# A change to a kernel

A Trainium2 kernel in raw Bass. Each change is traced through the code before it is run; then its result is given, and at the end why.

## The inputs

From the reference program:

~~~python
D_MODEL = 1024
BATCH = 1
SEQ = 512
DEPTH = 1
N_META = 16
CHUNK = 128
PAD = CHUNK - N_META
RET_HEADS = 4
RET_DK = D_MODEL // RET_HEADS
RET_DV = 2 * RET_DK
SB_HEADS = D_MODEL // 64
SB_DH = 64
D_FF = -(-8 * D_MODEL // (3 * 256)) * 256
ROPE_BASE = 10000.0
NORM_EPS = 1e-6
GN_EPS = 1e-5
PROJ_SPLIT = (
    RET_HEADS * RET_DK,
    RET_HEADS * RET_DK,
    RET_HEADS * RET_DV,
    RET_HEADS * RET_DV,
    SB_HEADS * SB_DH,
    SB_HEADS * SB_DH,
    SB_HEADS * SB_DH,
    D_MODEL,
    D_MODEL,
)
PROJ_WIDTH = sum(PROJ_SPLIT)
HEAD_DIM = 64
MIX_WIDTH = D_MODEL
W_A = MIX_WIDTH // 2
W_B = MIX_WIDTH - W_A
N_HEADS_A = W_A // HEAD_DIM
N_HEADS_B = W_B // HEAD_DIM
CONV_A_WIDTH = 3
CONV_B_WIDTH = 31
IN_PROJ_WIDTH = 3 * W_A + 2 * W_B
D_FF_2 = ((8 * D_MODEL // 3 + 255) // 256) * 256
RMS_EPS = 1e-6
LN_EPS = 1e-5
_drawn_inputs = setup_inputs
def setup_inputs(seed=0):
    out = dict(first_inputs(seed))
    for name, value in second_inputs(seed + 1).items():
        if name != "x":
            out[name + "_2"] = value
    return out
def setup_inputs(seed=0):
    import zlib
    import numpy as np
    out = dict(_drawn_inputs(seed))
    spreads = {}
    factors = {'norm_mix_post': 2.669,
     'norm_ffn_pre': 2.716,
     'norm_ffn_post': 12.965,
     'conv_b_bias_2': 43.416,
     'ln_b_gain_2': 155.24,
     'ln_b_bias_2': 200.0,
     'pre_mix_norm_2': 4.566,
     'post_mix_norm_2': 15.38,
     'pre_ffn_norm_2': 3.675,
     'post_ffn_norm_2': 17.784,
     'meta_tokens_2': 2.678}
    for name, (base, spread) in spreads.items():
        noise = np.random.default_rng([zlib.crc32(name.encode()), seed]).standard_normal(out[name].shape)
        drawn = base * np.exp(spread * noise) if base else spread * noise
        out[name] = __import__('jax').numpy.asarray(drawn.astype(out[name].dtype))
    for name, factor in factors.items():
        out[name] = (out[name] * factor).astype(out[name].dtype)
    return out
~~~

## The kernel

This version passes the check below. Parts that the changes do not touch are left out, as marked.

~~~python
from contextlib import ExitStack
import numpy as np
import concourse.bass as bass
from concourse import mybir
F32 = mybir.dt.float32
F32R = mybir.dt.float32r
ACT = mybir.ActivationFunctionType
ALU = mybir.AluOpType
P = 128
D = 1024
DT = D // P
SEQ = 512
META = 16
# ... lines 14 to 17 left out
UNIT = 2048
# ... lines 19 to 68 left out
START, N_UNITS, N_STRIPS = plan()
ADDED = (START["conv_b"][0] + 2, START["w_out2_b"][0] + 1)
N_ADDED = ADDED[1] - ADDED[0]
TOKENS = (slice(0, HALF - META), slice(HALF - META, SEQ))
COLUMNS = ((META, HALF), (HALF, FULL))
# ... lines 74 to 76 left out
class Early:
    def __init__(self, n):
        self.n, self.first = n, HALVED[n]
        earlier = [f for m, f in HALVED.items() if m < n]
        self.order = len(earlier)
# ... lines 82 to 85 left out
    def add(self, k):
# ... lines 87 to 93 left out
class Place:
    def __init__(self, phase, i=0, per_u=0, per_s=0, depth=2, first=0):
        assert per_u % 2 == 0 and per_s % depth == 0
        self.depth = depth
        self.first = first
        self.phase = phase
        self.u0, self.s0 = START[phase]
        self.i, self.per_u, self.per_s = i, per_u, per_s
    def unit(self, j):
        return self.u0 + j - self.per_u * self.first + self.per_u * self.i
    def ring(self, j):
        return (self.u0 + j) % 2
    def loads(self, j):
        return (self.u0 + j) // 2 + 1 - (self.per_u // 2) * self.first + (self.per_u // 2) * self.i
    def strip(self, j):
        return self.s0 + j - self.per_s * self.first + self.per_s * self.i
    def four(self):
        assert self.s0 % 4 == 0
        return Place(self.phase, self.i, self.per_u, self.per_s, 4, self.first)
    def eight(self):
        return Place(self.phase, self.i, self.per_u, self.per_s, 8, self.first)
    def bank(self, j):
        if self.depth == 8:
            return (j + 4) % 8
        return (self.s0 + j) % self.depth * max(1, 4 // self.depth)
# ... lines 119 to 123 left out
    def at(self, name, i=0):
# ... lines 125 to 130 left out
def build(nc, units, xfm, meta2, consts, dec, vecs, out):
# ... lines 132 to 140 left out
    acc = sb("acc", [P, DT, SEQ])
    w_raw = [sb(f"w_raw{n}", [P, UNIT]) for n in range(2)]
    w_hi = [sb(f"w_hi{n}", [P, UNIT], F32R) for n in range(2)]
    w_lo = [sb(f"w_lo{n}", [P, UNIT], F32R) for n in range(2)]
    ones = sb("ones", [P, P])
    vec = sb("vec", [P, VEC_COLS])
    psum = ctx.enter_context(nc.psum_tensor("psum", [P, 8, 512], F32))
# ... lines 148 to 210 left out
    std = sb("std", [P, FULL])
    sq = sb("sq", [P, 2, FULL])
    normed = sb("normed", [P, 2, FULL])
# ... lines 214 to 238 left out
    w_loaded = [sem("w_loaded0"), sem("w_loaded1")]
    w_hi_ready = sem("w_hi_ready")
    w_lo_ready = sem("w_lo_ready")
    w_neg_ready = sem("w_neg_ready")
    w_lo_added = [sem("w_lo_added0"), sem("w_lo_added1")]
    strip_done = sem("strip_done")
    strip_free = sem("strip_free")
# ... lines 246 to 255 left out
    std_ready = sem("std_ready")
# ... lines 257 to 259 left out
    post_done = sem("post_done")
# ... lines 261 to 265 left out
    std_half = sem("std_half")
    scaled_half = sem("scaled_half")
    post_half = sem("post_half")
# ... lines 269 to 309 left out
    c_act = Steps(sem("c_act"), ["y_hi0", "y_hi1", "y_hi2", "y_hi3", "zsq0", "zsq1", "zsq2", "zsq3", "ln", "std",
# ... lines 311 to 341 left out
    def as_f32(ap):
        return ap.bitcast(F32)
    def scaled(n):
        return DT * (n - (n > 2) - (n > 6))
    def g_col(name, k):
        o = VEC[name] + k
        return vec[:, o:o + 1]
# ... lines 349 to 357 left out
    def _(sync):
# ... lines 359 to 365 left out
        sync.dma_start(w_raw[0][:, :], units[0, :, :]).then_inc(w_loaded[0], 16)
        constant(acc[:, 0:2, :].rearrange("p a b -> p (a b)")[:, 0:N_CMAT * P], 1)
        sync.dma_start(w_raw[1][:, :], units[1, :, :]).then_inc(w_loaded[1], 16)
        constant(rot[:, :, :].rearrange("p a b -> p (a b)"), 0)
        def load(u, slot, less):
            sync.wait_ge(w_hi_ready, u - 1)
            if type(u) is int and added(u - 2):
                sync.wait_ge(*lo_added(u - 2))
            else:
                sync.wait_ge(w_lo_ready, u - 1 - less)
            sync.dma_start(w_raw[slot][:, :], units[bass.ds(u, 1), :, :].rearrange("a p c -> (a p) c"))\
                .then_inc(w_loaded[slot], 16)
# ... lines 378 to 381 left out
        def loads(first, last, less=0):
            n = (last - first) // 2
            if last <= first:
                return
            def body(i):
                for slot in range(2):
                    load(first + 2 * i + slot, (first + slot) % 2, less)
            loop(sync, n, body)
            if (last - first) % 2:
                load(last - 1, (last - 1) % 2, less)
        loads(2, START["head0"][0] + 2)
        sync.wait_ge(strip_free, START["head0"][1])
        load_decay(0)
        loads(START["head0"][0] + 2, START["heads"][0] + 6)
# ... lines 396 to 406 stand in the diff
            a, b = COLUMNS[part]
            sync.dma_start(out.rearrange("p (a b) -> p a b", a=DT)[:, k:k + n, TOKENS[part]], h[:, k:k + n, a:b])\
                .then_inc(stored, 16)
        for n in range(2):
            sync.wait_ge(post_half, DT * Early(7).order + 4 * n + 4)
            store(4 * n, 4, 0)
        for n in range(4):
            sync.wait_ge(post_done, 3 * DT + 2 * n + 2)
            store(2 * n, 2, 1)
        sync.wait_ge(stored, 16 * 6)
    @block.gpsimd
    def _(pool):
        nc.gpsimd.memset(ones[:, :], 1.0).then_inc(ones_ready, 1)
        pool.wait_ge(x_lo_ready, DT)
        for r in range(2):
            other = slice(SB_DH * (1 - r), SB_DH * (2 - r))
            for n, x in enumerate((K_hi, K_lo)):
                if r or n:
                    pool.wait_ge(keys_padded, 2 * r + n)
                nc.gpsimd.memset(as_f32(x[other, :, r, :]), 0.0).then_inc(keys_padded, 1)
        for n, x in enumerate((VM_hi[MROWS:P, :, :], VM_lo[MROWS:P, :, :], m_hi[MROWS:P, :], m_lo[MROWS:P, :])):
            pool.wait_ge(keys_padded, 4 + n)
            nc.gpsimd.memset(as_f32(x), 0.0).then_inc(keys_padded, 1)
        pool.wait_ge(keys_padded, 8)
        pool.wait_ge(cmat_ready, 1)
        nc.gpsimd.memset(acc[:, :, :], 0.0).then_inc(memset_done, 1)
        pool.wait_ge(strip_free, START["head0"][1])
        nc.gpsimd.memset(ret[:, :, :], 0.0).then_inc(ret_zero, 1)
        for x in (RVM_hi, RVM_lo, SM_hi, SM_lo):
            nc.gpsimd.memset(as_f32(x[:, :]), 0.0).then_inc(ret_zero, 1)
        for n in range(2):
            if n:
                for u in range(*ADDED):
                    pool.wait_ge(w_neg_ready, u - ADDED[0] + 1)
                    pool.dma_start(as_f32(w_lo[u % 2][:, :]), w_raw[u % 2][:, :], accum_op=ALU.add)\
                        .then_inc(w_lo_added[u % 2], 16)
            pool.wait_ge(post_done, (2 * n + 1) * DT)
            nc.gpsimd.memset(acc[:, :, :], 0.0).then_inc(acc_zero, 1)
    @block.tensor
    def _(pe):
        def mm3(dst, w2, x2, first, last, sig=None):
            nc.tensor.matmul(dst, w2[0], x2[0], start=first, stop=False, skip_group_check=True)
# ... lines 449 to 452 left out
        def weights_ready(at, j):
            u = at.unit(j)
            if added(u):
                pe.wait_ge(w_hi_ready, u + 1)
                pe.wait_ge(*lo_added(u))
            else:
                pe.wait_ge(w_lo_ready, u + 1 - (N_ADDED if at.u0 + j >= ADDED[1] else 0))
        def take(at, s, after_wide=None):
            if after_wide is not None and after_wide < 3:
                pe.wait_ge(strip_free, at.strip(s) - (1, 2, 2)[after_wide])
            elif not (type(at.strip(s)) is int and at.strip(s) < at.depth):
                pe.wait_ge(strip_free, at.strip(s) + 1 - at.depth)
        def unit(at, j, s, kind, width, x, cs=None, ready=None, after_wide=False, together=2):
            weights_ready(at, j)
            w = [ring3(r[at.ring(j)], kind) for r in (w_hi, w_lo)]
            tiles = {"P": 8, "R": 4, "D": 2}[kind]
            cs = range(STRIPS[kind]) if cs is None else cs
            groups = [cs[:together]] + [[c] for c in cs[together:]] if ready else [[c] for c in cs]
            halves = [(0, HALF), (HALF, FULL)] if width == FULL else [(META, FULL)]
            for group in groups:
                for c in group:
                    take(at, s + c, c if after_wide else None)
                for k in range(tiles):
                    if ready and group is groups[0]:
                        pe.wait_ge(*ready(k))
                    for c in group:
                        for n, (a, b) in enumerate(halves):
                            end = k == tiles - 1 and n == len(halves) - 1
                            mm3(psum[:, at.bank(s + c) + n, 0:b - a], [y[:, k, c * P:(c + 1) * P] for y in w],
                                x(k, a, b), k == 0, k == tiles - 1, (strip_done, 1) if end else None)
        def counted(sem, before):
            return lambda k: (sem, before + k + 1)
# ... lines 485 to 488 left out
        def sums(n, width, ks=range(DT)):
            if n and ks[0] == 0:
                pe.wait_ge(std_ready, 2 * n - 1)
# ... lines 492 to 498 left out
        def post_sums(n, first):
            own = (DT - 2, DT - 1) if n % 2 else (DT - 1,)
            pe.wait_ge(std_ready, 2 * n - 1)
# ... lines 502 to 516 left out
        def half_sums(n, part):
            e, cols = Early(n), TOKENS[part]
            dst = psum[:, e.sums(part), 0:cols.stop - cols.start]
            if part == 0:
                pe.wait_ge(std_ready, 2 * n - 1)
                pe.wait_ge(sq_added, DT * n + e.first - 1)
                pe.wait_ge(sq_half_added, e.add(DT - 3))
# ... lines 524 to 543 left out
        def keep_warm(n, bank=5):
# ... lines 545 to 573 left out
        def key_strip(at, j, s, ready=None, first=False):
# ... lines 575 to 602 left out
        def logs(g):
            for b in (1, 2, 0):
# ... lines 605 to 610 left out
                for b2 in range(b + 1, BLOCKS):
                    c0 = P * (b2 - b)
# ... lines 613 to 696 left out
        at = Place("quad_start")
# ... lines 698 to 766 left out
        at = Place("head0")
# ... lines 768 to 787 left out
        def ffn(tag, n):
# ... lines 789 to 831 left out
            unit(at, 0, 0, "D", SEQ, m, [0, 1])
            for c in range(2, DT):
                take(at, c)
# ... lines 835 to 848 left out
        at = Place("conv_b")
        for j in range(4):
            unit(at, j, 2 * j, "P", FULL, from_x, None, counted(x_lo_ready, 2 * DT) if j == 0 else None)
        at = Place("conv_a")
        for j in range(6):
            unit(at, j, 2 * j, "P", FULL if j % 3 < 2 else SEQ, from_x)
        y2 = seq_of(y2_hi, y2_lo)
        at = Place("w_out2_a").eight()
# ... lines 857 to 861 left out
        unit(at, 0, 0, "R", SEQ, y2, [0, 1], counted(y2_ready, 0))
        pe.wait_ge(strip_free, START["w_out2_a"][1])
        sum_of("mean", MEAN_BANK, "zp", z_pair)
        unit(at, 0, 0, "R", SEQ, y2, [2, 3])
        sum_of("var", VAR_BANK, "zq", lambda pair: z_squares(2 * pair))
        unit(at, 1, 4, "R", SEQ, y2, [0, 1])
        pe.wait_ge(c_dve.sem, c_dve.at("zc3"))
        unit(at, 1, 4, "R", SEQ, y2, [2])
        pe.wait_ge(c_act.sem, c_act.at("ln"))
        unit(at, 1, 4, "R", SEQ, y2, [3])
        at = Place("w_out2_b").eight()
        y_b = lambda k, a, b: y2(CT + k, a, b)
        unit(at, 0, 0, "R", SEQ, y_b, None, counted(y2_ready, CT), False, 4)
        weights_ready(at, 1)
        for c in range(4):
            half(5, at, 1, 4, "R", y_b, c, 0)
        for c in range(4):
            pe.wait_ge(*((acc_half, Early(5).tile(6)) if c == 3 else (strip_free, at.strip((0, 1, 3)[c]) + 1)))
            half(5, at, 1, 4, "R", y_b, c, 1)
            if c == 0:
                pe.wait_ge(strip_free, at.strip(2) + 1)
                half_sums(5, 0)
        ffn("_2", 1)
    @block.scalar
    def _(act):
        def a(out_, in_, f, **kw):
            return nc.scalar.activation(out_, in_, f, **kw)
        def split_hi(at, j):
            act.wait_ge(w_loaded[at.ring(j)], 16 * (at.loads(j) + 1))
            u = at.unit(j)
            if type(u) is int and added(u + 2):
                a(w_lo[at.ring(j)][:, :], w_raw[at.ring(j)][:, :], ACT.Copy, scale=-1.0).then_inc(w_neg_ready, 1)
            a(place_of(at.unit(j) + 2, at.ring(j))[0], w_raw[at.ring(j)][:, :], ACT.Copy).then_inc(w_hi_ready, 1)
        def strips(at, s, n=1):
            act.wait_ge(strip_done, at.strip(s) + n)
        def norm(n, src, width, k_split=None, first=None):
            if not first and n != 4:
                use("ln, exp")
            for k in range(DT):
                if first:
                    first(k)
# ... lines 903 to 911 left out
            if width == FULL:
                dst, ps = wide(std[:, :]), psum[:, 6:8, 0:HALF]
            else:
                dst, ps = std[:, 0:SEQ], psum[:, 6, :]
# ... lines 916 to 918 left out
            a(dst, ps, ACT.Ln, scale=1.0 / D, bias=g_col(eps, 0)).then_inc(std_ready, 1)
            act.wait_ge(std_ready, 2 * n + 1)
            a(dst, dst, ACT.Exp, scale=-0.5).then_inc(std_ready, 1)
            if n % 4 == 2:
                a(eps_v[:, :], ps, ACT.Identity, scale=NORM_EPS / P, bias=g_col("eps_v", 0)).then_inc(eps_ready, 1)
            if k_split is not None:
                for k in range(DT):
                    act.wait_ge(norm_scaled, scaled(n) + k + 1)
                    a(X_hi[:, k, 0:width] if width == FULL else X_hi[:, k, META:FULL],
                      normed[:, k % 2, 0:width], ACT.Copy).then_inc(x_hi_ready, 1)
        def squares(n, tile, width, ready, then=None):
# ... lines 930 to 946 left out
        def softplus(g):
# ... lines 948 to 951 left out
            for n, cols, ready in ((1, H1, "abs2"), (0, H0, "abs0")):
                act.wait_ge(hd_act.sem, hd_act.at(ready, g))
                a(sp[:, cols], sp[:, cols], ACT.Exp, scale=-1.0).then_inc(*hd_act.step(f"exp{n}"))
            for n, cols in ((1, H1), (0, H0)):
                act.wait_ge(hd_act.sem, hd_act.at(f"exp{n}", g))
                a(sp[:, cols], sp[:, cols], ACT.Ln, bias=g_col("one", 0)).then_inc(*hd_act.step(f"ln{n}"))
            for n, cols, ready in ((1, H1, "sp2"), (0, H0, "sp0")):
                act.wait_ge(hd_dve.sem, hd_dve.at(ready, g))
                a(sp_hi[:, cols], sp[:, cols], ACT.Copy).then_inc(*hd_act.step(f"hi{n}"))
        def weights(g):
            act.wait_ge(hd_dve.sem, hd_dve.at("all3", g))
            a(sp_all_hi[:, :], sp[:, 0:SEQ], ACT.Copy).then_inc(*hd_act.step("all_hi"))
            for half, cols, parts in ((1, H1, (1, 2)), (0, H0, (0,))):
# ... lines 965 to 969 left out
                a(a_hi[:, cols], a_f[:, cols], ACT.Copy).then_inc(*hd_act.step(f"a_hi{half}"))
        def meta_softplus(p):
# ... lines 972 to 976 left out
            a(m_f[0:MROWS, :], m_f[0:MROWS, :], ACT.Ln, bias=g_col("one", 0)[0:MROWS]).then_inc(*mk_act.step("m_ln"))
# ... lines 978 to 1036 left out
        at = Place("quad_start")
        act.wait_ge(x_lo_ready, DT)
        a(XM[:, :, 0:2 * META].rearrange("p k (r m) -> p k r m", r=2),
          as_f32(X_lo[:, :, 0:META]).unsqueeze(2).broadcast_to([P, DT, 2, META]), ACT.Copy).then_inc(quad_ready, 1)
        a(XM[:, :, 2 * META:3 * META], as_f32(X_hi[:, :, 0:META]), ACT.Copy).then_inc(quad_ready, 1)
# ... lines 1042 to 1047 left out
        act.wait_ge(w_lo_ready, 2)
# ... lines 1049 to 1054 left out
        at = Place("quad_end")
        strips(at, 7)
        split_hi(at, 0)
        def gates(phase):
            use("sigmoid")
            act.wait_ge(strip_free, START[phase][1])
# ... lines 1061 to 1078 left out
        def head_body(at, i, has_next):
# ... lines 1080 to 1125 left out
            a(r_std[:, :], r_std[:, :], ACT.Exp, scale=-0.5).then_inc(*r_act.step("std"))
# ... lines 1127 to 1141 left out
        at = Place("head0")
# ... lines 1143 to 1149 left out
        head_body(Place("head_last"), RET_HEADS - 1, False)
        at = Place("head_out")
        for k in range(DT):
            act.wait_ge(mixed, k + 1)
            a(X_hi[:, k, META:FULL], acc[:, k, :], ACT.Copy).then_inc(m_split_hi, 1)
            if k % 4 == 3:
                split_hi(at, k // 4)
        def full_square(n, k, at):
# ... lines 1158 to 1160 left out
            a(sq[:, k % 2, 0:SEQ] if k else sq_sum, acc[:, k, :], ACT.Square).then_inc(sq_done, 1)
        def half_square(n, k, part, at):
            e, cols = Early(n), TOKENS[part]
            if part:
                act.wait_ge(strip_free, at.strip(k) + 1)
            else:
                act.wait_ge(acc_half, e.tile(k))
            if part == 0 and k - 2 >= e.first:
                act.wait_ge(sq_half_added, e.add(k - 2))
            elif k > 2:
                act.wait_ge(sq_added, DT * n + k - 2)
            a(sq[:, k % 2, cols], acc[:, k, cols], ACT.Square).then_inc(sq_done if part else sq_half, 1)
        def half_std(n, part):
            e, cols = Early(n), TOKENS[part]
            if part:
                act.wait_ge(sq_added, DT * (n + 1))
            else:
                act.wait_ge(sum_half, e.order + 1)
                act.wait_ge(norm_scaled, scaled(n))
            ready, before = (std_ready, 2 * n) if part else (std_half, 2 * e.order)
            eps = "no_eps" if n % 4 == 3 else "norm_eps"
            a(std[:, cols], psum[:, e.sums(part), 0:cols.stop - cols.start], ACT.Ln, scale=1.0 / D, bias=g_col(eps, 0))\
                .then_inc(ready, 1)
            act.wait_ge(ready, before + 1)
            a(std[:, cols], std[:, cols], ACT.Exp, scale=-0.5).then_inc(ready, 1)
        def x_hi_of(n, k, part, gain):
            c0, c1 = COLUMNS[part]
            act.wait_ge(*((post_done, DT * (n // 2) + k + 1) if part else (post_half, DT * Early(n).order + k + 1)))
            a(X_hi[:, k, c0:c1], h[:, k, c0:c1], ACT.Copy, scale=g_col(gain, k))\
                .then_inc(x_hi_ready if part else x_hi_half, 1)
        at = Place("w_out")
# ... lines 1192 to 1202 stand in the diff
        half_square(1, 7, 1, at)
        x_hi_of(1, 1, 0, "pre_ffn")
        x_hi_of(1, 2, 0, "pre_ffn")
        half_std(1, 1)
        for k in range(3, DT):
            x_hi_of(1, k, 0, "pre_ffn")
        def pre_ffn(n, gain, at):
            norm(n, squares(n, lambda k: h[:, k, META:FULL], SEQ, lambda k: None,
                            lambda k: split_hi(at, 1) if k == 2 else None), SEQ, None,
                 lambda k: x_hi_of(n - 1, k, 1, gain))
        pre_ffn(2, "pre_ffn", Place("ffn0"))
        def ffn(tag, n):
            def gate_up(at, j, s, i, split=True):
# ... lines 1216 to 1218 left out
                if split:
                    split_hi(at, j)
                    strips(at, s + 3)
                    split_hi(at, j + 1)
# ... lines 1223 to 1225 left out
            def two(at, i0, final):
                for m in range(2):
                    gate_up(at, 3 * m, 12 * m, i0 + m + 1)
                    hidden(i0 + m + 1, (m + 1) % 2)
                    strips(at, 12 * m + 11)
                    if not (final and m == 1):
                        split_hi(at, 3 * m + 2)
            base = FF_PAIRS * n
            use("sigmoid")
            gate_up(Place("ffn0" + tag, depth=6), 0, 0, base, False)
# ... lines 1236 to 1241 left out
            if n == 0:
                norm(3, squares(3, lambda k: acc[:, k, :], SEQ,
# ... lines 1244 to 1258 left out
        norm(4, squares(4, lambda k: h[:, k, :], FULL, lambda k: act.wait_ge(post_done, DT + k + 1)), FULL, 2)
        use("sigmoid")
        act.wait_ge(strip_free, START["conv_b"][1])
        at = Place("conv_b")
        def take(at, s, n, f, dst, free=None):
            for c in range(2):
                strips(at, s + c)
                if free:
                    act.wait_ge(*free)
                if n == FULL:
                    a(wide(dst[:, c, :]), strip_view(at.bank(s + c), FULL), f).then_inc(strip_free, 1)
                else:
                    a(dst[:, c, :], strip_view(at.bank(s + c), SEQ), f).then_inc(strip_free, 1)
        for t in range(CT):
            if t >= 2:
                act.wait_ge(c_dve.sem, c_dve.at(f"glu{t - 2}"))
            for n, (f, dst) in enumerate(((ACT.Sigmoid, conv_sig), (ACT.Copy, glu_val))):
                strips(at, 2 * t + n)
                a(wide(dst[:, t % 2, :]), strip_view(at.bank(2 * t + n), FULL), f).then_inc(strip_free, 1)
            split_hi(at, t)
        at = Place("conv_a")
        for half in range(2):
            for j, (dst, n, free) in enumerate(((c_in, FULL, (y2_ready, 2)), (u_in, FULL, (y2_ready, 2)), (b_in, SEQ, (y2_ready, 2)))):
                take(at, 6 * half + 2 * j, n, ACT.Copy, dst, free if half else None)
                if j < 2:
                    split_hi(at, 3 * half + j)
# ... lines 1285 to 1287 left out
            split_hi(at, 3 * half + 2)
        at = Place("w_out2_a").eight()
        def first_half(ms):
            for m in ms:
                strips(at, m)
                a(acc[:, m, :], strip_view(at.bank(m), SEQ), ACT.Copy).then_inc(strip_free, 1)
        use("ln, exp")
        first_half(range(2))
# ... lines 1296 to 1298 left out
        first_half(range(2, 4))
        split_hi(at, 0)
        act.wait_ge(c_pe.sem, c_pe.at("var1"))
        a(std[:, 0:SEQ], psum[:, VAR_BANK, :], ACT.Ln, scale=1.0 / WB, bias=g_col("ln_eps", 0)).then_inc(*c_act.step("ln"))
        act.wait_ge(c_act.sem, c_act.at("ln"))
        a(std[:, 0:SEQ], std[:, 0:SEQ], ACT.Exp, scale=-0.5).then_inc(*c_act.step("std"))
# ... lines 1305 to 1307 left out
            a(y2_hi[:, CT + t, :], z[:, t, :], ACT.Copy).then_inc(*c_act.step(f"zhi{t}"))
        for t in range(CT):
            act.wait_ge(c_dve.sem, c_dve.at(f"zn{t}"))
            if t >= 2:
                act.wait_ge(c_dve.sem, c_dve.at(f"yb{t - 2}"))
            for name, f, dst in (("sig", ACT.Sigmoid, normed), ("lin", ACT.Identity, conv_sig)):
                a(dst[:, t % 2, 0:SEQ], z[:, t, :], f, scale=g_col("ln_gain", t), bias=g_col("ln_bias", t))\
                    .then_inc(*c_act.step(f"{name}{t}"))
            if t:
# ... lines 1317 to 1334 stand in the diff
        half_std(5, 0)
        half_square(5, 5, 1, at)
        x_hi_of(5, 0, 0, "pre_ffn2")
        half_square(5, 6, 1, at)
        x_hi_of(5, 1, 0, "pre_ffn2")
        half_square(5, 7, 1, at)
        x_hi_of(5, 2, 0, "pre_ffn2")
        half_std(5, 1)
        for k in range(3, DT):
            x_hi_of(5, k, 0, "pre_ffn2")
        pre_ffn(6, "pre_ffn2", Place("ffn0_2"))
        ffn("_2", 1)
    @block.vector
    def _(dve):
        v = nc.vector
        def split_lo(at, j):
            dve.wait_ge(w_hi_ready, at.unit(j) + 3)
            hi, lo = place_of(at.unit(j) + 2, at.ring(j))
# ... lines 1353 to 1358 stand in the diff
            dve.wait_ge(std_ready, 2 * n + 2)
            cols = slice(0, FULL) if width == FULL else slice(META, FULL)
            def lo(k):
                dve.wait_ge(x_hi_ready, DT * s + k + 1)
                v.tensor_tensor(X_lo[:, k, cols], normed[:, k % 2, 0:width], as_f32(X_hi[:, k, cols]),
                                ALU.subtract).then_inc(x_lo_ready, 1)
            for k in range(DT):
                if k >= 2:
                    dve.wait_ge(x_lo_ready, DT * s + k - 1)
                stt(normed[:, k % 2, 0:width], h[:, k, cols], g_col(gain, k), std[:, 0:width],
                    ALU.mult, ALU.mult).then_inc(norm_scaled, 1)
# ... lines 1370 to 1372 left out
        def norm_add(n, p, gain, then=None):
            dve.wait_ge(std_ready, 2 * n + 2)
            for k in range(DT):
                stt(normed[:, k % 2, 0:SEQ], acc[:, k, :], g_col(gain, k), std[:, 0:SEQ],
                    ALU.mult, ALU.mult).then_inc(norm_scaled, 1)
                dve.wait_ge(norm_scaled, scaled(n) + k + 1)
                v.tensor_tensor(h[:, k, META:FULL], h[:, k, META:FULL], normed[:, k % 2, 0:SEQ], ALU.add)\
                    .then_inc(post_done, 1)
                if then:
                    then(k)
        def first_split(u):
            dve.wait_ge(w_loaded[u], 16)
            v.tensor_copy(w_hi[u][:, :], w_raw[u][:, :]).then_inc(w_hi_ready, 1)
            dve.wait_ge(w_hi_ready, u + 1)
            v.tensor_tensor(w_lo[u][:, :], w_raw[u][:, :], as_f32(w_hi[u][:, :]), ALU.subtract)\
                .then_inc(w_lo_ready, 1)
        def add_squares(n, k):
            dve.wait_ge(sq_done, DT * n + k + 1)
            if k > 1:
                dve.wait_ge(sq_added, DT * n + k - 1)
            dst = normed[:, 0, :] if n == 0 else sq_sum if n % 2 else h_sq[:, :]
            v.tensor_tensor(dst, dst, sq[:, k % 2, 0:SEQ if n else FULL], ALU.add).then_inc(sq_added, 1)
        def add_half_squares(n, k, part):
            e, cols = Early(n), TOKENS[part]
# ... lines 1397 to 1400 left out
            if part == 0 and k > e.first:
                dve.wait_ge(sq_half_added, e.add(k - 1))
            else:
                dve.wait_ge(sq_added, DT * n + k - 1)
            v.tensor_tensor(sq_sum[:, cols], sq_sum[:, cols], sq[:, k % 2, cols], ALU.add)\
                .then_inc(sq_added if part else sq_half_added, 1)
        def half_strip(n, at, k, part, copy=False):
            e, cols = Early(n), TOKENS[part]
            if part:
                strips(at, k)
            else:
                dve.wait_ge(half_done, e.tile(k))
            dst, src = acc[:, k, cols], psum[:, e.bank(k, part), 0:cols.stop - cols.start]
            ins = v.tensor_copy(dst, src) if copy else v.tensor_tensor(dst, dst, src, ALU.add)
            ins.then_inc(strip_free if part else acc_half, 1)
            if e.first < k < DT - 1:
# ... lines 1417 to 1446 stand in the diff
        first_split(0)
        dve.wait_ge(vec_in, 16)
        for n in range(4):
            dve.wait_ge(x_in[n], 16)
        norm_split(0, 0, FULL, "pre_mix")
        first_split(1)
        dve.wait_ge(consts_in, 16)
        def softplus(g, first=None, then=None):
            if first:
                first()
            for n in (1, 2, 0):
# ... lines 1458 to 1460 left out
                stt(sp[:, off:off + w], psum[:, 4 + bank, 0:w], 0.0, sp[:, off:off + w], ALU.max, ALU.add)\
                    .then_inc(*hd_dve.step(f"sp{n}"))
            for n, cols in ((1, slice(SEQ, PACKED)), (0, slice(0, SEQ))):
                dve.wait_ge(hd_act.sem, hd_act.at(f"hi{n}", g))
                v.tensor_tensor(sp_lo[:, cols], sp[:, cols], as_f32(sp_hi[:, cols]), ALU.subtract)\
                    .then_inc(*hd_dve.step(f"sp_lo{n}"))
            if then:
                then()
            for b in range(1, BLOCKS):
                dve.wait_ge(hd_dve.sem, hd_dve.at(f"all{b - 1}" if b > 1 else "sp_lo0", g))
                v.tensor_tensor(sp[:, b * P:SEQ], sp[:, b * P:SEQ], sp[:, KEY_OFF[b]:KEY_OFF[b] + KEY_LEN[b]],
                                ALU.add).then_inc(*hd_dve.step(f"all{b}"))
        def weights(g):
            dve.wait_ge(hd_act.sem, hd_act.at("all_hi", g))
            v.tensor_tensor(sp_all_lo[:, :], sp[:, 0:SEQ], as_f32(sp_all_hi[:, :]), ALU.subtract)\
                .then_inc(*hd_dve.step("all_lo"))
            for half, cols in ((1, slice(SEQ, PACKED)), (0, slice(0, SEQ))):
                dve.wait_ge(hd_act.sem, hd_act.at(f"a_hi{half}", g))
                v.tensor_tensor(a_lo[:, cols], a_f[:, cols], as_f32(a_hi[:, cols]), ALU.subtract)\
                    .then_inc(*hd_dve.step(f"a_lo{half}"))
        def meta_softplus(p):
            dve.wait_ge(mk_act.sem, mk_act.at("m_ln", p))
            stt(m_f[0:MROWS, :], psum[0:MROWS, 7, :], 0.0, m_f[0:MROWS, :], ALU.max, ALU.add).then_inc(*mk_dve.step("m_sp"))
            dve.wait_ge(mk_act.sem, mk_act.at("m_hi", p))
            v.tensor_tensor(m_lo[0:MROWS, :], m_f[0:MROWS, :], as_f32(m_hi[0:MROWS, :]), ALU.subtract).then_inc(*mk_dve.step("m_lo"))
        def meta_weights(p):
            dve.wait_ge(mk_act.sem, mk_act.at("am_hi", p))
            v.tensor_tensor(m_lo[0:MROWS, :], m_f[0:MROWS, :], as_f32(m_hi[0:MROWS, :]), ALU.subtract).then_inc(*mk_dve.step("am_lo"))
# ... lines 1489 to 1493 left out
        def y_lo(t, p):
            dve.wait_ge(y_hi_ready, p + 1)
            v.tensor_tensor(Y_lo[:, t, :], Y[:, :], as_f32(Y_hi[:, t, :]), ALU.subtract).then_inc(y_lo_ready, 1)
# ... lines 1497 to 1507 left out
        def meta_keys_of(t, at, s):
# ... lines 1509 to 1512 left out
            v.tensor_copy(KM_lo[:, :].rearrange("p (h r m) -> p h r m", h=2, r=2),
                          as_f32(K_lo[:, t, :, 0:META]).unsqueeze(1).broadcast_to(twice)).then_inc(km_ready, 1)
# ... lines 1515 to 1537 left out
        def add_up(dst, at, s, ms, norm=None):
            for n, m in enumerate(ms):
# ... lines 1540 to 1542 left out
                if norm and m == 1 and norm % 4 == 3:
                    dve.wait_ge(sq_done, DT * norm + 1)
                    dve.wait_ge(eps_ready, norm // 4 + 1)
                    v.tensor_tensor(sq_sum, sq_sum, eps_v[:, :], ALU.add).then_inc(eps_added, 1)
# ... lines 1547 to 1596 left out
        at = Place("quad_start")
# ... lines 1598 to 1608 left out
        at = Place("quad_end")
# ... lines 1610 to 1629 left out
        def second_tile(x, s, width, at, i, hi, lo):
# ... lines 1631 to 1636 left out
            v.tensor_tensor(fold(spare[1]), strip_view(at.bank(s), width), cos, ALU.mult).then_inc(strip_free, 1)
# ... lines 1638 to 1654 left out
        def head_body(at, i, has_next):
            dve.wait_ge(r_pe.sem, r_pe.at("scores", i))
            dve.wait_ge(decay_loaded, 16 * (i + 1))
            for n in range(2):
                for half in range(2):
# ... lines 1660 to 1666 left out
                    else:
                        ins.then_inc(*r_dve.step(f"V_lo{s}"))
                        dve.wait_ge(r_act.sem, r_act.at(f"VM_hi{n}", i))
                        cols = slice(256 * n, 256 * (n + 1))
# ... lines 1671 to 1674 left out
            for b in range(BLOCKS):
                v.tensor_tensor(S_f[:, KEY_OFF[b]:KEY_OFF[b] + KEY_LEN[b]],
                                psum[:, 4 + KEY_BANK[b], KEY_COL[b]:KEY_COL[b] + KEY_LEN[b]],
                                decay[:, 0, 0:KEY_LEN[b]], ALU.mult).then_inc(*r_dve.step(f"S{b}"))
# ... lines 1679 to 1681 left out
            v.tensor_tensor(S_lo[:, :], S_f[:, :], as_f32(S_hi[:, :]), ALU.subtract).then_inc(*r_dve.step("S_lo"))
# ... lines 1683 to 1694 left out
            for e in range(1, 4):
                dve.wait_ge(r_dve.sem, r_dve.at(f"y{e}" if e == 1 else f"ys{e - 1}", i))
                v.tensor_tensor(S_f[:, 0:SEQ], RY[:, 0, :] if e == 1 else S_f[:, 0:SEQ], RY[:, e, :],
                                ALU.add).then_inc(*r_dve.step(f"ys{e}"))
# ... lines 1699 to 1705 left out
            for e in range(1, 4):
# ... lines 1707 to 1709 left out
                v.tensor_tensor(squares[0], squares[0], squares[e], ALU.add).then_inc(*r_dve.step(f"sqs{e}"))
            v.tensor_tensor(RY[:, :, :], RY[:, :, :], silu_g[:, :, :], ALU.mult).then_inc(*r_dve.step("yg"))
# ... lines 1712 to 1719 left out
            dve.wait_ge(r_act.sem, r_act.at("std", i))
# ... lines 1721 to 1725 left out
            for e in range(4):
                v.tensor_tensor(RY[:, e, :], RY[:, e, :], r_std[:, :], ALU.mult).then_inc(*r_dve.step(f"z{e}"))
# ... lines 1728 to 1738 left out
            else:
                for n in range(3):
                    ms = range(3 * n, min(3 * n + 3, DT))
                    for m in ms:
                        dve.wait_ge(strip_free, at.strip(8 + m) + 1)
                        v.tensor_tensor(ret[:, m, :], ret[:, m, :], gate[:, m, 0:SEQ], ALU.mult)\
                            .then_inc(gate_used, 1)
                    for m in ms:
                        dve.wait_ge(gate_used, DT + m + 1)
                        v.tensor_tensor(acc[:, m, :], acc[:, m, :], ret[:, m, :], ALU.add).then_inc(premixed, 1)
                    split_lo(at, 5 + n)
        at = Place("head0")
# ... lines 1751 to 1753 left out
        split_lo(at, 0)
# ... lines 1755 to 1758 left out
        split_lo(at, 1)
        gates("gate_b", lambda m, gate: v.tensor_tensor(acc[:, m, :], acc[:, m, :], gate, ALU.mult)
# ... lines 1761 to 1764 left out
        head_body(Place("head_last"), RET_HEADS - 1, False)
        at = Place("head_out").four()
        def mixed_lo(m):
            dve.wait_ge(m_split_hi, m + 1)
            v.tensor_tensor(X_lo[:, m, META:FULL], acc[:, m, :], as_f32(X_hi[:, m, META:FULL]), ALU.subtract)\
                .then_inc(m_split_lo, 1)
        for m in range(DT):
            strips(at, m)
            dve.wait_ge(premixed, m + 1)
            v.tensor_tensor(ret[:, m, :], strip_view(at.bank(m), SEQ), gate[:, m, 0:SEQ], ALU.mult)\
# ... lines 1775 to 1777 left out
            dve.wait_ge(strip_free, at.strip(m) + 1)
            v.tensor_tensor(acc[:, m, :], acc[:, m, :], ret[:, m, :], ALU.add).then_inc(mixed, 1)
            if m % 4 == 3:
                split_lo(at, m // 4)
        mixed_lo(DT - 1)
        def out_product(phase, n):
            at = Place(phase).four()
            for m in range(6):
                strips(at, m)
# ... lines 1787 to 1805 stand in the diff
            def gate_up(at, j, s, i, split=True):
                for c in range(2):
                    strips(at, s + c)
                    v.tensor_tensor(gate_in[:, c, :], strip_view(at.bank(s + c), SEQ), std[:, 0:SEQ], ALU.mult)\
                        .then_inc(strip_free, 1)
                if split:
                    split_lo(at, j)
                for c in range(2):
                    dve.wait_ge(f_act.sem, f_act.at(f"sig{c}", i))
                    v.tensor_tensor(silu_a[:, c, :], silu_a[:, c, :], gate_in[:, c, :], ALU.mult)\
                        .then_inc(*f_dve.step(f"act{c}"))
                for c in range(2):
                    strips(at, s + 2 + c)
                    dve.wait_ge(f_dve.sem, f_dve.at(f"act{c}", i))
                    v.tensor_tensor(silu_a[:, c, :], silu_a[:, c, :], strip_view(at.bank(s + 2 + c), SEQ), ALU.mult)\
# ... lines 1821 to 1823 left out
            def hidden_lo(i, slot):
                dve.wait_ge(f_act.sem, f_act.at("M_hi", i))
                v.tensor_tensor(M_lo[:, slot, :, :], silu_a[:, :, :], as_f32(M_hi[:, slot, :, :]), ALU.subtract)\
                    .then_inc(*f_dve.step("M_lo"))
            def two(at, i0, final):
                for m in range(2):
                    gate_up(at, 3 * m, 12 * m, i0 + m + 1)
                    add_up(acc, at, 12 * m + 4, range(3))
                    split_lo(at, 3 * m + 1)
                    hidden_lo(i0 + m + 1, (m + 1) % 2)
                    add_up(acc, at, 12 * m + 7, range(3, DT))
                    if not (final and m == 1):
                        split_lo(at, 3 * m + 2)
            base = FF_PAIRS * n
            at = Place("ffn0" + tag, depth=6)
            dve.wait_ge(std_ready, 2 * (4 * n + 2) + 2)
# ... lines 1840 to 1844 left out
            if n:
                two(Place("ffn_last" + tag, depth=6), base + 2 * rounds, True)
            at = Place("ffn_end" + tag, depth=6)
            if n == 0:
                add_up(acc, at, 0, range(DT), 3)
                return
            add_up(acc, at, 0, range(2), 7)
            for k in range(2, DT):
                half_strip(7, at, k, 0)
# ... lines 1854 to 1861 stand in the diff
        norm_add(3, 1, "post_ffn")
        split_lo(Place("ffn_end"), 0)
        norm_split(4, 2, FULL, "pre_mix2")
        LEFT = TAPS_B - 1
        pad = LEFT - META
        v.memset(glu[:, :, 0:pad], 0.0).then_inc(*c_dve.step("pad"))
        steps = [0]
        def taps(n):
            for _ in range(n):
# ... lines 1871 to 1873 left out
                w = g_col("conv_b_w", t * TAPS_B + k)
                if k == 0:
                    ins = v.tensor_scalar(z[:, t, :], shifted, w, g_col("conv_b_bias", t), ALU.mult, ALU.add)
                else:
                    dve.wait_ge(conv_step, TAP_ORDER.index((t, k - 1)) + 1)
                    ins = stt(z[:, t, :], shifted, w, z[:, t, :], ALU.mult, ALU.add)
                ins.then_inc(conv_step, 1)
                steps[0] += 1
        def pair_of(pair):
            dve.wait_ge(conv_step, z_done(2 * pair + 1))
            v.tensor_tensor(z_pair(pair), z[:, 2 * pair, :], z[:, 2 * pair + 1, :], ALU.add)\
                .then_inc(*c_dve.step(f"zp{pair}"))
        def gated_linear(t):
            dve.wait_ge(strip_free, Place("conv_b").strip(2 * t + 1) + 1)
            v.tensor_tensor(glu[:, t, pad:], conv_sig[:, t % 2, :], glu_val[:, t % 2, :], ALU.mult)\
                .then_inc(*c_dve.step(f"glu{t}"))
            dve.wait_ge(c_dve.sem, c_dve.at(f"glu{t}"))
        def short_conv(half):
            at, o = Place("conv_a"), 6 * half
            dve.wait_ge(strip_free, at.strip(o + 3) + 1)
            for c in range(2):
                v.tensor_tensor(u_in[:, c, :], c_in[:, c, :], u_in[:, c, :], ALU.mult)\
                    .then_inc(*c_dve.step(f"u{2 * half + c}"))
            for k in range(TAPS_A):
                for c in range(2):
                    w = g_col("conv_a_w", (2 * half + c) * TAPS_A + k)
# ... lines 1900 to 1902 left out
                    if k == 0:
                        ins = v.tensor_scalar(c_in[:, c, 0:SEQ], shifted, w, None, ALU.mult)
# ... lines 1905 to 1914 left out
        def y_a_lo(half):
            for c in range(2):
                t = 2 * half + c
                dve.wait_ge(c_act.sem, c_act.at(f"y_hi{t}"))
                v.tensor_tensor(y2_lo[:, t, :], c_in[:, c, 0:SEQ], as_f32(y2_hi[:, t, :]), ALU.subtract)\
# ... lines 1920 to 1940 left out
        def squares_of(pair):
            dve.wait_ge(c_act.sem, c_act.at(f"zsq{2 * pair + 1}"))
            v.tensor_tensor(z_squares(2 * pair), z_squares(2 * pair), z_squares(2 * pair + 1), ALU.add)\
# ... lines 1944 to 1946 left out
        for t in range(CT):
            stt(z[:, t, :], psum[:, MEAN_BANK, :], -1.0 / WB, z[:, t, :], ALU.mult, ALU.add).then_inc(*c_dve.step(f"zc{t}"))
# ... lines 1949 to 1951 left out
        dve.wait_ge(c_act.sem, c_act.at("std"))
        for t in range(CT):
            v.tensor_tensor(z[:, t, :], z[:, t, :], std[:, 0:SEQ], ALU.mult).then_inc(*c_dve.step(f"zn{t}"))
        def z_lo(t):
            dve.wait_ge(c_act.sem, c_act.at(f"zhi{t}"))
            v.tensor_tensor(y2_lo[:, CT + t, :], z[:, t, :], as_f32(y2_hi[:, CT + t, :]), ALU.subtract)\
                .then_inc(y2_ready, 1)
        for t in range(CT):
            dve.wait_ge(c_act.sem, c_act.at(f"lin{t}"))
            v.tensor_tensor(z[:, t, :], conv_sig[:, t % 2, 0:SEQ], normed[:, t % 2, 0:SEQ], ALU.mult)\
                .then_inc(*c_dve.step(f"yb{t}"))
# ... lines 1963 to 1969 stand in the diff
        add_up(acc, at, 0, range(3), 5)
        split_lo(at, 1)
# ... lines 1972 to 1991 stand in the diff
def tap_order():
    tiles = [0] * 13 + [1, 0] * 18 + [1, 2] * 7 + [1, 3] * 6 + [3, 2] * 24 + [3]
    return [(t, tiles[:q].count(t)) for q, t in enumerate(tiles)]
TAP_ORDER = tap_order()
assert sorted(TAP_ORDER) == [(t, k) for t in range(CT) for k in range(TAPS_B)]
MEAN_BANK, VAR_BANK = 2, 3
def z_done(t):
    return TAP_ORDER.index((t, TAPS_B - 1)) + 1
# ... lines 2000 to 2003 left out
for _name, _n in (("norm_eps", 1), ("no_eps", 1), ("eps_v", 1), ("gn_eps", 1), ("ln_eps", 1), ("one", 1), ("pre_mix", 8), ("post_mix", 8),
                  ("pre_ffn", 8), ("post_ffn", 8), ("pre_mix2", 8), ("post_mix2", 8), ("pre_ffn2", 8),
                  ("post_ffn2", 8), ("conv_a_w", CT * TAPS_A), ("conv_b_w", CT * TAPS_B), ("conv_b_bias", CT),
# ... lines 2007 to 2115 left out
~~~

## The check

Each version is built for the chip and then run in the instruction-level simulator with its race detector on. The run must end, and the outputs must be finite and agree with the reference within bounds. A version can fail by a data race, a semaphore race, a deadlock, NaN or inf, wrong values, a read of memory that it has not written, or a refusal by the build. The simulator fills memory that was never written with NaN and refuses most reads of bytes that still belong to an earlier tile.

## Change 1, to the kernel above

~~~diff
--- before.py
+++ after.py
@@ -396,11 +396,11 @@
         for n in range(1, RET_HEADS):
             load_decay(n)
             loads(START["heads"][0] + 8 * (n - 1) + 6, START["heads"][0] + 8 * n + (6 if n < RET_HEADS - 1 else 2))
-        loads(START["head_last"][0] + 2, START["ffn0"][0] - 2)
+        loads(START["head_last"][0] + 2, START["ffn0"][0])
         sync.wait_ge(m_split_lo, DT)
         sync.dma_start(h[:, :, :].rearrange("p a b -> p (a b)"), xfm).then_inc(x_loaded, 16)
         sync.dma_start(meta2_f[:, :, :].rearrange("p a b -> p (a b)"), meta2).then_inc(x_loaded, 16)
-        loads(START["ffn0"][0] - 2, ADDED[0] + 2)
+        loads(START["ffn0"][0], ADDED[0] + 2)
         for u in range(ADDED[0] + 2, N_UNITS):
             load(u, u % 2, N_ADDED)
         def store(k, n, part):
@@ -1192,11 +1192,11 @@
         use("ln, exp")
         for k in range(6):
             full_square(1, k, at)
-            for j in {1: (0,), 3: (1,), 5: (2, 3)}.get(k, ()):
+            for j in {1: (0,), 3: (1,), 4: (2,), 5: (3,)}.get(k, ()):
                 split_hi(at, j)
         half_square(1, 6, 0, at)
+        half_square(1, 7, 0, at)
         split_hi(Place("ffn0"), 0)
-        half_square(1, 7, 0, at)
         half_square(1, 6, 1, at)
         half_std(1, 0)
         x_hi_of(1, 0, 0, "pre_ffn")
@@ -1317,18 +1317,18 @@
                 z_hi(t - 1)
         z_hi(CT - 1)
         first_half(range(4, DT))
-        split_hi(at, 1)
         at = Place("w_out2_b")
         act.wait_ge(y2_ready, DT)
+        act.wait_ge(w_hi_ready, at.unit(1) + 1)
         split_hi(at, 0)
         use("ln, exp")
         for k in range(4):
             full_square(5, k, at)
             if k == 2:
                 split_hi(at, 1)
+        split_hi(Place("ffn0_2"), 0)
         half_square(5, 4, 0, at)
         half_square(5, 5, 0, at)
-        split_hi(Place("ffn0_2"), 0)
         half_square(5, 6, 0, at)
         half_square(5, 7, 0, at)
         half_square(5, 4, 1, at)
@@ -1353,6 +1353,15 @@
             v.tensor_tensor(lo, w_raw[at.ring(j)][:, :], as_f32(hi), ALU.subtract).then_inc(w_lo_ready, 1)
         def strips(at, s, n=1):
             dve.wait_ge(strip_done, at.strip(s) + n)
+        def split_both(at, j, s):
+            u, ring = at.unit(j) + 2, at.ring(j)
+            dve.wait_ge(w_loaded[ring], 16 * (at.loads(j) + 1))
+            dve.wait_ge(w_hi_ready, u)
+            strips(at, s)
+            v.tensor_copy(w_hi[ring][:, :], w_raw[ring][:, :]).then_inc(w_hi_ready, 1)
+            dve.wait_ge(w_hi_ready, u + 1)
+            v.tensor_tensor(w_lo[ring][:, :], w_raw[ring][:, :], as_f32(w_hi[ring][:, :]), ALU.subtract)\
+                .then_inc(w_lo_ready, 1)
         def stt(out_, in0, scalar, in1, op0, op1):
             return v.scalar_tensor_tensor(out=out_, in0=in0, scalar=scalar, in1=in1, op0=op0, op1=op1)
         def norm_split(n, s, width, gain):
@@ -1417,30 +1426,44 @@
                 add_half_squares(n, k - 1, part)
             elif k == e.first and part == 0:
                 add_squares(n, k - 1)
-        def add_half(n, gain, k, part):
+        def add_halves(n, gain, part, then):
             e, cols, (c0, c1) = Early(n), TOKENS[part], COLUMNS[part]
             done, before = (norm_scaled, scaled(n)) if part else (scaled_half, DT * e.order)
-            if k == 0:
-                dve.wait_ge(*((std_ready, 2 * n + 2) if part else (std_half, 2 * e.order + 2)))
-            stt(normed[:, k % 2, cols], acc[:, k, cols], g_col(gain, k), std[:, cols], ALU.mult, ALU.mult)\
-                .then_inc(done, 1)
-            dve.wait_ge(done, before + k + 1)
-            v.tensor_tensor(h[:, k, c0:c1], h[:, k, c0:c1], normed[:, k % 2, cols], ALU.add)\
-                .then_inc(post_done if part else post_half, 1)
+            dve.wait_ge(*((std_ready, 2 * n + 2) if part else (std_half, 2 * e.order + 2)))
+            added_to, first = (post_done, DT * (n // 2)) if part else (post_half, DT * e.order)
+            for k in range(DT + 1):
+                if 1 < k < DT:
+                    dve.wait_ge(added_to, first + k - 1)
+                if k < DT:
+                    stt(normed[:, k % 2, cols], acc[:, k, cols], g_col(gain, k), std[:, cols], ALU.mult, ALU.mult)\
+                        .then_inc(done, 1)
+                if k:
+                    dve.wait_ge(done, before + k)
+                    v.tensor_tensor(h[:, k - 1, c0:c1], h[:, k - 1, c0:c1], normed[:, (k - 1) % 2, cols], ALU.add)\
+                        .then_inc(added_to, 1)
+                then(k)
         def split_half(n, gain, k, part):
             c0, c1 = COLUMNS[part]
             ffn_n = n // 4
             dve.wait_ge(*((x_hi_ready, DT * (2 * ffn_n + 1) + k + 1) if part else (x_hi_half, DT * ffn_n + k + 1)))
             stt(X_lo[:, k, c0:c1], h[:, k, c0:c1], g_col(gain, k), as_f32(X_hi[:, k, c0:c1]),
                 ALU.mult, ALU.subtract).then_inc(x_lo_ready if part else x_lo_half, 1)
+        def first_half(n, post, pre, late):
+            def then(k):
+                if k > 1:
+                    split_half(n, pre, k - 2, 0)
+                late(k)
+            add_halves(n, post, 0, then)
+            split_half(n, pre, DT - 1, 0)
         def second_half(n, post, pre, at):
-            for k in range(DT + 1):
-                if k < DT:
-                    add_half(n, post, k, 1)
-                if k:
-                    split_half(n, pre, k - 1, 1)
-                    if k > 2:
-                        add_squares(n + 1, k - 2)
+            def then(k):
+                if k > 1:
+                    split_half(n, pre, k - 2, 1)
+                if k > 3:
+                    add_squares(n + 1, k - 3)
+            add_halves(n, post, 1, then)
+            split_half(n, pre, DT - 1, 1)
+            add_squares(n + 1, DT - 2)
             split_lo(at, 1)
         for k in range(1, DT - 1):
             add_squares(0, k)
@@ -1787,19 +1810,14 @@
                 v.tensor_copy(acc[:, m, :], strip_view(at.bank(m), SEQ)).then_inc(strip_free, 1)
                 if 1 < m:
                     add_squares(n, m - 1)
-                for j in {1: (0,), 3: (1,), 5: (2, 3)}.get(m, ()):
+                for j in {1: (0,), 3: (1,), 4: (2,), 5: (3,)}.get(m, ()):
                     split_lo(at, j)
             half_strip(n, at, 6, 0, True)
             half_strip(n, at, 7, 0, True)
+            half_strip(n, at, 6, 1, True)
             split_lo(Place("ffn0"), 0)
-            half_strip(n, at, 6, 1, True)
             dve.wait_ge(x_loaded, 32)
-            add_half(n, "post_mix", 0, 0)
-            half_strip(n, at, 7, 1, True)
-            for k in range(DT):
-                split_half(n, "pre_ffn", k, 0)
-                if k < DT - 1:
-                    add_half(n, "post_mix", k + 1, 0)
+            first_half(n, "post_mix", "pre_ffn", lambda k: half_strip(n, at, 7, 1, True) if k == 1 else None)
         out_product("w_out", 1)
         second_half(1, "post_mix", "pre_ffn", Place("ffn0"))
         def ffn(tag, n):
@@ -1854,8 +1872,7 @@
             for k in range(2, DT):
                 half_strip(7, at, k, 1)
             for part in range(2):
-                for k in range(DT):
-                    add_half(7, "post_ffn2", k, part)
+                add_halves(7, "post_ffn2", part, lambda k: None)
         ffn("", 0)
         v.tensor_copy(h[:, :, 0:META], meta2_f[:, :, :]).then_inc(memset_done, 1)
         dve.wait_ge(memset_done, 2)
@@ -1963,7 +1980,7 @@
             if t:
                 z_lo(t - 1)
         z_lo(CT - 1)
-        split_lo(Place("w_out2_a"), 1)
+        split_both(Place("w_out2_a"), 1, 7)
         at = Place("w_out2_b").eight()
         split_lo(at, 0)
         dve.wait_ge(strip_free, at.strip(0))
@@ -1972,20 +1989,12 @@
         add_up(acc, at, 3, range(3, 4), 5)
         half_strip(5, at, 4, 0)
         half_strip(5, at, 5, 0)
-        split_lo(Place("ffn0_2"), 0)
         half_strip(5, at, 6, 0)
         half_strip(5, at, 7, 0)
         half_strip(5, at, 4, 1)
+        split_lo(Place("ffn0_2"), 0)
         half_strip(5, at, 5, 1)
-        add_half(5, "post_mix2", 0, 0)
-        half_strip(5, at, 6, 1)
-        split_half(5, "pre_ffn2", 0, 0)
-        add_half(5, "post_mix2", 1, 0)
-        half_strip(5, at, 7, 1)
-        for k in range(1, DT):
-            split_half(5, "pre_ffn2", k, 0)
-            if k < DT - 1:
-                add_half(5, "post_mix2", k + 1, 0)
+        first_half(5, "post_mix2", "pre_ffn2", lambda k: half_strip(5, at, 5 + k, 1) if 0 < k < 3 else None)
         second_half(5, "post_mix2", "pre_ffn2", Place("ffn0_2"))
         ffn("_2", 1)
     ctx.close()
~~~

### Trace

1. Hunks, in order.
- sync: the split point between two `loads` runs moves from `ffn0-2` to `ffn0`, around the `m_split_lo` wait and the DMA into `h`.
- act, w_out: weight split j=2 moves from k=5 to k=4. `half_square(1, 7, 0)` now precedes `split_hi(Place("ffn0"), 0)`.
- act, w_out2: `split_hi(w_out2_a, 1)` is removed and a `w_hi_ready` wait added. `split_hi(ffn0_2, 0)` moves before the half squares.
- dve: new `split_both` writes `w_hi`, `w_lo` and increments `w_hi_ready`, `w_lo_ready`.
- dve: `add_half` becomes `add_halves`, a one-tile-skewed pipeline on `normed`, `h`. New `first_half`; `second_half` is rewritten.
- dve, w_out: the same j move, `half_strip(6,1)` before the ffn0 split, strip 7 part 1 as a `late` call.
- dve, n=7: two `add_halves` calls.
- dve, w_out2: `split_both(..., 1, 7)` replaces `split_lo`; the order of half strips and `split_lo` changes.

2. Sync. Can `loads` up to `ffn0-1` block before the wait on `m_split_lo`? Eight w_out strips at two per P unit give four units, so ffn0-2 and ffn0-1 are w_out units 2 and 3. `load(u)` waits for `w_hi_ready, u - 1` and `w_lo_ready, u - 1`: unit u-2 split, i.e. w_out units 0 and 1. Those splits are issued at head_out k=3 and k=7, and on dve `split_lo(at, 1)` stands before `mixed_lo(DT - 1)`. Neither needs `x_loaded`. The `h` DMA keeps its own wait. Slots follow `(first + slot) % 2`, so the new start changes nothing in the ring.

3. w_out, j=2 at k=4. Act: `full_square(1,4)`, then split of unit w_out+4 (ffn0 unit 0). Dve at m=4: copy, `add_squares(1,3)`, `split_lo(at,2)`. Act's square 4 needs the sum of tile 2, which dve added at m=3, so no cycle. Square 5 needs the sum of tile 3, which is added at m=4 before that split. The load of w_out+4 needs unit w_out+2 split, done at k=1.

4. Where does that split write? The destination is `place_of(at.unit(j) + 2, at.ring(j))`, whose body is left out. If it were the even ring slot, strip 5 could still be reading w_out unit 2. The printed code speaks against this: for `w_out2_b`, `split_hi(at, 0)` writes ffn0_2 unit 0 after only `y2_ready`, while PE may not yet have used w_out2_b unit 0 in the even slot; and w_out j=3 was split at k=5, before strips 6 and 7. So ffn0's units 0 and 1 must lie elsewhere, if the two ffn phases are treated alike. What that other region aliases is unseen; this stays a residual risk.

5. `split_hi(Place("ffn0"), 0)` is unit ffn0+2. Its slot's former unit is w_out+2, strips 4 and 5, finished by square 5. It now follows square (7,0), which needs `acc_half` from `half_strip(7,0)` and `sq_added` 8+5 from `half_strip(6,0)`. Dve does both before `split_lo(ffn0,0)`. `half_strip(6,1)` waits only on PE. No cycle.

6. `split_both(w_out2_a, 1, 7)`: u = w_out2_a+3 = w_out2_b+1. ADDED ends at w_out2_b+1 exclusive, so u is not an added unit and needs no `w_neg_ready`. Is the slot free? `strips(at, s)` waits for strip 7 of w_out2_a, the last of strips 4..7 that read this odd slot; PE had waited `lo_added` for it, so the accumulate DMA is ordered too. The loaded wait is `16 * (at.loads(j) + 1)`, the same number as in act's `split_hi`. An F32R `tensor_copy` on dve is what `first_split` already does, from SBUF to SBUF.

7. Semaphore order with two incrementing engines. Dve waits `w_hi_ready >= u`, so act's unit u-1 is counted; dve brings it to u+1. Act waits `at.unit(1) + 1` = w_out2_b+2 = u+1 before its next increment. No other increment can meet these waits. The Trainium skill says a same-engine read after write needs a semaphore on VectorE; the low part waits `w_hi_ready, u + 1`. Sync's load of w_out2_b+3 waits `w_hi_ready` w_out2_b+2 and `w_lo_ready` w_out2_b+2-N_ADDED, so it does not overwrite `w_raw` early. Circularity: PE's strip 7 needs act's `ln` and dve's `zc3`, both past. Act's `first_half(4..7)` and `y2_ready` need nothing after `split_both`.

8. Act's earlier `split_hi(ffn0_2, 0)`, unit w_out2_b+4, even slot last used by w_out2_b unit 0, strips 0..3. It follows `full_square(5,3)`; that wait's lines are left out, but it reads `acc` tile 3, produced from strip 3. Its load needs w_out2_b+2 split, and dve does `split_lo(at, 0)` before the adds. Dve's later `split_lo(ffn0_2,0)` comes after act, with no reverse need.

9. `add_halves` by hand, n=5 part 0: done = `scaled_half`, before 8; added_to = `post_half`, first 8. k=0: stt0. k=1: stt1 in slot 1, wait scaled 9, add0, post 9. k=2: wait post 9 (add0 has read slot 0), stt2, wait scaled 10, add1. k=7: wait post 14, i.e. add5, which read slot 1. k=8: no stt, wait scaled 16, add7. The first `normed` overwrite follows dve's own reads `yb2`/`yb3` and the act exchanges behind them. Part 1: n=1 `post_done` base 0, n=5 base 16, n=7 base 24, equal to the bases in `x_hi_of` and the store loop; `scaled` gives 8, 32, 40.

10. Interleaving for n=5. stt0 needs `half_std(5,0)`: act has squares up to (4,1), and PE's `half_sums(5,0)` needs the half sum from `half_strip(6,0)`. At k=1, `half_strip(5,6,1)` adds tile 5 part 1; act's square (5,1) needs `sq_added` 43, present, and strip 5 free. Act's x0 needs post 9, issued before that strip. Square (6,1) needs 44, added in `half_strip(5,5,1)`. k=2: `split_half(0)` needs x0, reachable; then strip 7. Act's x1 needs post 10, square (7,1) needs strip 7 and 45. k=5: `split_half(3)` needs x3 behind `half_std(5,1)`, which needs no later dve item visible here; the old order required the same with fewer adds issued.

11. n=1: stt0, stt1, add0, then `half_strip(7,1)`. Act's x0 needs post 1; square (7,1) needs that strip. x1 needs add1 at k=2, and `split_half(0)` needs x0 only. Closed.

12. `second_half`: splits k-2, sums k-3. Act's square 3 reuses slot 1 and needs sum 1, issued at k=4 after `split_half(2)`, which needs x2, placed before act's tile 3. Square 5 needs sum 3 at k=6; `split_half(4)` there needs x4, after square 3 only. End: `split_half(7)` needs square 6, thus sum 4 at k=7. Sums run 1..6 as before. `h` is read after `x_hi` waits that follow `post_done`, so dve's own write is ordered.

13. Weighing: nothing printed yields a cycle, a race or a wrong count. The riskiest new access is dve's write of `w_hi` in `split_both`, closed by `strips(at, s)` with s=7 and `dve.wait_ge(w_hi_ready, u)`. The main doubt is the unseen `place_of` for j=2 at k=4, which would be a data race. The version is expected to pass.

Verdict before the run: it passes the check (chance of passing: 81 in 100).

### Result

The version failed with a data race.

~~~text
PsumBankConflict: PSUM bank conflict (core 0): PE WRITE(psum) and the earlier Activation READ(psum) both use PSUM bank 0, partitions 0-31, and nothing orders them: the earlier instruction is Activation instruction #747 and engine PE is only synchronized with Activation instructions through #746.
Prior Instruction I-8990 : ACT Activation wait:S[strip_done]>=317 out=[dt.float32@acc_set+2048:[[4096, 128], [1, 512]]] in=[dt.float32@psum_set:[[4096, 128], [1, 512]], 0, 1, 0] func=ActivationFunctionType.Copy  update:S[strip_free]++1
Current Instruction I-6384 :  PE Matmult wait:S[w_lo_ready]>=96 out=[dt.float32@psum_set:[[4096, 128], [1, 248]]] in=[dt.float32r@y2_hi_set+2048:[[4096, 128], [1, 248]], dt.float32r@w_hi0_set:[[2048, 128], [1, 128]]] start_tensor_calc=True stop_tensor_calc=False tile_size=(128, 128) tile_position=(0, 0) 
~~~

## Trying a fix

PE's matmul writes bank 0 after waiting `w_lo_ready` >= 96; Activation #747 still reads that bank into `acc` tile 4, and PE is ordered only through #746. The reader is `first_half(range(4, DT))`, m=4: bank (4+4)%8=0. The writer is `half(5, at, 1, 4, "R", y_b, 0, 0)`, 248 wide. Unit 0's `take` calls reach only `at.strip(3) + 1 - 8`, so strips 0 to 3 of `w_out2_a`. Formerly act ran `split_hi(at, 1)` after its four reads, dve's low part waited for it, and `weights_ready(at, 1)` inherited the order. `split_both` severs that chain. PE needs the count once all of `w_out2_a`'s strips are free, `at.strip(0)`. Waiting there covers banks 0 to 3 and leaves the early dve split in place.

~~~diff
--- before.py
+++ after.py
@@ -874,4 +874,5 @@
         unit(at, 0, 0, "R", SEQ, y_b, None, counted(y2_ready, CT), False, 4)
         weights_ready(at, 1)
+        pe.wait_ge(strip_free, at.strip(0))
         for c in range(4):
             half(5, at, 1, 4, "R", y_b, c, 0)
~~~

The count `at.strip(0)` includes act's four reads of tiles 4 to 7, so PE's first halves follow them. Dve's first increment for `w_out2_b` comes after its own wait for this count, so it cannot stand in for an act read. Those reads need only strips PE has finished, so no cycle arises. The remaining risk is another order that the old act-to-dve split carried, or a left-out alias behind the earlier `ffn0` split. Chance of passing: 84 in 100.

The patched version passed the check.

The run confirms that TensorE's wait on `at.strip(0)` cures the conflict; the patched version was not run on a chip. It adds more order than needed: the first half strip waits for all four late copies, though it needs one; the kernel before the change ordered it after all four as well. In ScalarE's order, waits on VectorE's `zn` and `yb` steps also stand before those copies. They are met by the time TensorE reaches the new wait, because unit 0 has by then waited for the last `y2_ready`, which follows ScalarE's `zhi3`. No hunk was tested alone.

## Why change 1 failed

The PSUM page of the Trainium skill has two engines on one bank and quadrant ordered by a semaphore. ScalarE's place in making unit 1's weights supplied that order before the change; `strips(at, s)` says only that a strip was computed, not copied out. On a chip an overlap raises `PSUM_COLLISION` and spoils the read, and an early write could replace an uncopied strip. How often it would occur is not run.

The trace in hindsight. Step 6 went wrong: "Is the slot free? `strips(at, s)` waits for strip 7". It checked the weight slot that `split_both` writes and not what `w_lo_ready` had also been carrying for TensorE's PSUM banks. Step 7 then said "Act's `first_half(4..7)` and `y2_ready` need nothing after `split_both`", a test for a cycle only. It never asked who still waits for those copies.

No step visited the loop after `weights_ready(at, 1)`, where the failing version shows no wait before `half(5, at, 1, 4, "R", y_b, c, 0)`, while `unit` calls `take(at, s + c, ...)` for each strip. The patched version has one wait on `strip_free` there.

Step 13's "nothing printed yields a cycle, a race or a wrong count" was false. The `strips(at, s)` with s=7 that it named does help to close the write of `w_hi`, but it does not order ScalarE's copies of tiles 4 to 7 before TensorE. Steps 4, 6 and 8 also have the slot parity reversed: unit 1 of `w_out2_b` lies in `w_hi0`, so the slot of step 6 is the even one and that of `w_out2_b` unit 0 the odd one. This slip had no part in the fault. Step 13's main doubt, `place_of`, is code that the patched version keeps unchanged, so it was not this fault.

To carry over. When a split or other producer moves to another engine, list every consumer of the semaphore it raises and ask which earlier reads and writes by the old engine that wait also covered. For each PSUM bank reused behind it, find a wait, direct or through a chain of other waits, that follows the copy-out (`strip_free` here); one that follows only the compute (`strip_done`) is not enough.
